# A change to a kernel

A Trainium2 kernel in Tile for eight cores. Each change is traced through the code before it is run; then its result is given, and at the end why.

## The reference

~~~python
import jax, jax.numpy as jnp
from jax import lax
import numpy as np
D_MODEL = 1024
BATCH = 1
SEQ = 2048
DEPTH = 1
N_META = 16
MIX_WIDTH = 2 * D_MODEL
DN_HEAD_DIM = 128
DN_WIDTH = D_MODEL
DN_HEADS = DN_WIDTH // DN_HEAD_DIM
DN_CONV = 4
CHUNK = 64
SC_WIDTH = MIX_WIDTH - DN_WIDTH
SC_CONV = 3
EPS = 1e-6
SPLITS = (
    3 * DN_WIDTH,
    4 * DN_WIDTH,
    4 * DN_WIDTH + DN_HEADS,
    4 * DN_WIDTH + 2 * DN_HEADS,
    4 * DN_WIDTH + 2 * DN_HEADS + SC_WIDTH,
    4 * DN_WIDTH + 2 * DN_HEADS + 2 * SC_WIDTH,
    4 * DN_WIDTH + 2 * DN_HEADS + 3 * SC_WIDTH,
)
IN_COLS = 4 * DN_WIDTH + 2 * DN_HEADS + 4 * SC_WIDTH
kernel_name = "hymba_gdn_shortconv_hybrid"
def rmsnorm(x, gain):
    xf = x.astype(jnp.float32)
    y = xf * lax.rsqrt(jnp.mean(xf * xf, axis=-1, keepdims=True) + EPS)
    return (y * gain.astype(jnp.float32)).astype(x.dtype)
def l2norm(x):
    return x * lax.rsqrt(jnp.sum(x * x, axis=-1, keepdims=True) + EPS)
def causal_dwconv(x, w):
    K = w.shape[0]
    L = x.shape[1]
    xp = jnp.pad(x, ((0, 0), (K - 1, 0), (0, 0)))
    y = xp[:, 0:L, :] * w[0]
    for j in range(1, K):
        y = y + xp[:, j:j + L, :] * w[j]
    return y
def chunk_gated_delta_rule(q, k, v, g, beta):
    Bsz, L, H, dk = q.shape
    dv = v.shape[-1]
    N = L // CHUNK
    def to_chunks(t):
        t = t.reshape((Bsz, N, CHUNK, H) + t.shape[3:])
        return jnp.moveaxis(t, 3, 1)
    q, k, v, g, beta = (to_chunks(t) for t in (q, k, v, g, beta))
    g = jnp.cumsum(g, axis=-1)
    idx = jnp.arange(CHUNK)
    causal = idx[:, None] >= idx[None, :]
    strict = idx[:, None] > idx[None, :]
    decay = jnp.exp(jnp.where(causal, g[..., :, None] - g[..., None, :], -jnp.inf))
    kk = jnp.einsum('bhnid,bhnjd->bhnij', k, k)
    a_low = jnp.where(strict, beta[..., :, None] * kk * decay, 0.0)
    tmat = a_low + jnp.eye(CHUNK, dtype=a_low.dtype)
    u = lax.linalg.triangular_solve(tmat, v * beta[..., None], left_side=True, lower=True, unit_diagonal=True)
    w = lax.linalg.triangular_solve(tmat, k * (beta * jnp.exp(g))[..., None], left_side=True, lower=True, unit_diagonal=True)
    qk = jnp.einsum('bhnid,bhnjd->bhnij', q, k) * decay
    q_dec = q * jnp.exp(g)[..., None]
    g_last = g[..., -1]
    k_dec = k * jnp.exp(g_last[..., None] - g)[..., None]
    xs = tuple(jnp.moveaxis(t, 2, 0) for t in (u, w, qk, q_dec, k_dec, jnp.exp(g_last)))
    def step(S, inp):
        u_c, w_c, qk_c, qd_c, kd_c, gl_c = inp
        v_new = u_c - jnp.einsum('bhcd,bhde->bhce', w_c, S)
        o = jnp.einsum('bhcd,bhde->bhce', qd_c, S) + jnp.einsum('bhij,bhje->bhie', qk_c, v_new)
        S = S * gl_c[..., None, None] + jnp.einsum('bhcd,bhce->bhde', kd_c, v_new)
        return S, o
    S0 = jnp.zeros((Bsz, H, dk, dv), jnp.float32)
    _, o = lax.scan(step, S0, xs)
    o = jnp.moveaxis(o, 0, 2)
    return jnp.moveaxis(o, 1, 3).reshape(Bsz, L, H, dv)
def hybrid_layer(x, norm_g, w_in, dn_conv_w, dn_A_log, dn_dt_bias, dn_out_g, sc_conv_w, w_out):
    Bsz, L, _ = x.shape
    f32 = jnp.float32
    h = rmsnorm(x, norm_g)
    p = h @ w_in
    qkv, dn_z, dn_a, dn_b, sc_b, sc_c, sc_h, sc_z = jnp.split(p, SPLITS, axis=-1)
    qkv = jax.nn.silu(causal_dwconv(qkv, dn_conv_w)).astype(f32)
    q, k, v = jnp.split(qkv, 3, axis=-1)
    q = l2norm(q.reshape(Bsz, L, DN_HEADS, DN_HEAD_DIM)) * (DN_HEAD_DIM ** -0.5)
    k = l2norm(k.reshape(Bsz, L, DN_HEADS, DN_HEAD_DIM))
    v = v.reshape(Bsz, L, DN_HEADS, DN_HEAD_DIM)
    g = -jnp.exp(dn_A_log.astype(f32)) * jax.nn.softplus(dn_a.astype(f32) + dn_dt_bias.astype(f32))
    beta = jax.nn.sigmoid(dn_b.astype(f32))
    pad_front = (-N_META) % CHUNK
    pad_back = (-(pad_front + L)) % CHUNK
    def padt(t):
        return jnp.pad(t, ((0, 0), (pad_front, pad_back)) + ((0, 0),) * (t.ndim - 2))
    o = chunk_gated_delta_rule(padt(q), padt(k), padt(v), padt(g), padt(beta))[:, pad_front:pad_front + L]
    o = rmsnorm(o, dn_out_g) * jax.nn.silu(dn_z.astype(f32).reshape(Bsz, L, DN_HEADS, DN_HEAD_DIM))
    o_dn = o.reshape(Bsz, L, DN_WIDTH).astype(x.dtype)
    y = sc_b * causal_dwconv(sc_c * sc_h, sc_conv_w)
    o_sc = (y * jax.nn.silu(sc_z)).astype(x.dtype)
    mix = jnp.concatenate([o_dn, o_sc], axis=-1)
    return x + mix @ w_out
def setup_float32(seed: int = 0) -> dict:
    key = jax.random.key(0)
    ks = jax.random.split(key, 12)
    x = jax.random.normal(ks[0], (BATCH, SEQ, D_MODEL), jnp.float32)
    meta_tokens = jax.random.normal(ks[1], (N_META, D_MODEL), jnp.float32)
    norm_g = 1.0 + 0.02 * jax.random.normal(ks[2], (DEPTH, D_MODEL), jnp.float32)
    w_in = jax.random.normal(ks[3], (DEPTH, D_MODEL, IN_COLS), jnp.float32) * (D_MODEL ** -0.5)
    dn_conv_w = jax.random.normal(ks[4], (DEPTH, DN_CONV, 3 * DN_WIDTH), jnp.float32) * (DN_CONV ** -0.5)
    dn_A_log = jnp.log(jax.random.uniform(ks[5], (DEPTH, DN_HEADS), jnp.float32, 1.0, 16.0))
    dt = jnp.exp(jax.random.uniform(ks[6], (DEPTH, DN_HEADS), jnp.float32, np.log(1e-3), np.log(1e-1)))
    dn_dt_bias = dt + jnp.log(-jnp.expm1(-dt))
    dn_out_g = 1.0 + 0.02 * jax.random.normal(ks[7], (DEPTH, DN_HEAD_DIM), jnp.float32)
    sc_conv_w = jax.random.normal(ks[8], (DEPTH, SC_CONV, SC_WIDTH), jnp.float32) * (SC_CONV ** -0.5)
    w_out = jax.random.normal(ks[9], (DEPTH, MIX_WIDTH, D_MODEL), jnp.float32) * (MIX_WIDTH ** -0.5)
    final_g = 1.0 + 0.02 * jax.random.normal(ks[10], (D_MODEL,), jnp.float32)
    return {"x": x, "meta_tokens": meta_tokens, "norm_g": norm_g, "w_in": w_in,
            "dn_conv_w": dn_conv_w, "dn_A_log": dn_A_log, "dn_dt_bias": dn_dt_bias,
            "dn_out_g": dn_out_g, "sc_conv_w": sc_conv_w, "w_out": w_out, "final_g": final_g}
def reference_float32(x, meta_tokens, norm_g, w_in, dn_conv_w, dn_A_log, dn_dt_bias, dn_out_g, sc_conv_w, w_out, final_g):
    Bsz = x.shape[0]
    meta = jnp.broadcast_to(meta_tokens[None].astype(x.dtype), (Bsz, N_META, D_MODEL))
    h = jnp.concatenate([meta, x], axis=1)
    for l in range(DEPTH):
        h = hybrid_layer(h, norm_g[l], w_in[l], dn_conv_w[l], dn_A_log[l], dn_dt_bias[l],
                         dn_out_g[l], sc_conv_w[l], w_out[l])
    return rmsnorm(h[:, N_META:], final_g)
_drawn_inputs = setup_float32
def setup_float32(seed=0):
    import zlib
    import numpy as np
    out = dict(_drawn_inputs(seed))
    spreads = {}
    factors = {'meta_tokens': 3.271, 'norm_g': 2.956, 'dn_out_g': 7.781, 'final_g': 2.921}
    for name, (base, spread) in spreads.items():
        noise = np.random.default_rng([zlib.crc32(name.encode()), seed]).standard_normal(out[name].shape)
        drawn = base * np.exp(spread * noise) if base else spread * noise
        out[name] = __import__('jax').numpy.asarray(drawn.astype(out[name].dtype))
    for name, factor in factors.items():
        out[name] = (out[name] * factor).astype(out[name].dtype)
    return out
def setup_inputs():
    return {k: jnp.asarray(v).astype(jnp.bfloat16) for k, v in setup_float32(0).items()}
def reference(**inputs):
    out = reference_float32(**{k: v.astype(jnp.float32) for k, v in inputs.items()})
    return jax.tree.map(lambda v: v.astype(jnp.bfloat16), out)
~~~

## The kernel

This version passes the check below. Parts that the changes do not touch are left out, as marked.

~~~python
import numpy as np
import ml_dtypes
import concourse.bass as bass
from concourse import mybir
from concourse.libnrt import PhysicalAddress, physical_to_logical_core_id
from concourse.replica_groups import get_dma_mask_from_physical
BF = mybir.dt.bfloat16
F32 = mybir.dt.float32
ALU = mybir.AluOpType
ACTF = mybir.ActivationFunctionType
GROUP = [list(range(8))]
D = 1024
NM = 16
NT = 17
POS = NT * 128
EPS = 1e-6
# ... lines 17 to 20 left out
def _consts():
    i = np.arange(128)
    ident = np.eye(128, dtype=np.float32)
    cum = (i[:, None] <= i[None, :]).astype(np.float32)
    strict = np.where(i[None, :] > i[:, None], 0.0, NEG).astype(np.float32)
    incl = np.where(i[None, :] >= i[:, None], 0.0, NEG).astype(np.float32)
    m1t = ((i[None, :] == i[:, None] + 1) & (i[:, None] % 2 == 0)).astype(np.float32)
    lev = []
    for b in LEVELS[:-1]:
        kb, ib = i[:, None] // b, i[None, :] // b
        lev.append(((kb + 1 == ib) & (kb % 2 == 0)).astype(np.float32))
    bf = np.concatenate([ident, strict, incl, m1t] + lev, axis=1)
    return bf.astype(ml_dtypes.bfloat16), cum
# ... lines 34 to 40 stand in the diff
        self.chains.append([prio, 0.0, None, gen])
    def run(self):
        while self.chains:
            ok = []
            for c in self.chains:
                if c[2] is not None and c[2] in self.ev:
                    c[1] = max(c[1], self.ev[c[2]])
                    c[2] = None
                if c[2] is None:
                    ok.append(c)
# ... lines 51 to 61 left out
            if r[0] == "wait":
# ... lines 63 to 83 left out
def kernel(tc, ins, outs):
    nc = tc.nc
    out = outs[0]
    V, S, P, T = nc.vector, nc.scalar, nc.gpsimd, nc.tensor
    x, w_in, w_out = ins["x"], ins["w_in"], ins["w_out"]
    pid = nc.partition_id()
# ... lines 90 to 99 left out
    ):
        xo = big.tile([128, 2, D], BF, name="xo")
        nc.sync.dma_start(out=xo[:, 0, :], in_=x[0, bass.ds(pid * 128, 128), :])
        C = big.tile([128, cbf.shape[1]], BF, name="C")
# ... lines 104 to 107 left out
        ident = C[:, 0:128]
# ... lines 109 to 115 left out
        wqkv = big.tile([128, 3, 8, 128], BF, name="wqkv", tag="wqkv")
# ... lines 117 to 133 left out
        ones1 = big.tile([128, 1], BF, name="ones1")
        V.memset(ones1[:], 1.0)
        mhalf = big.tile([128, 4], F32, name="mhalf")
        V.memset(mhalf[:], -0.5)
        eb = big.tile([128, 1], F32, name="eb")
        V.memset(eb[:], EPS)
        hm = big.tile([128, 8, 128], BF, name="hm", tag="hm")
# ... lines 141 to 144 left out
        def rsq(a):
            p, n = a.shape
            P.tensor_scalar(a, a, EPS, None, ALU.add)
            P.tensor_tensor(a, a, mhalf[0:p, 0:n], ALU.pow)
        def stats(src, n):
            ss = work.tile([128, 1], F32, name="ss", bufs=3)
            xs = work.tile([128, D], BF, name="xs", tag="xs", bufs=3)
# ... lines 152 to 154 left out
        def scaled(src, n, st):
            xs, ss = st
# ... lines 157 to 162 left out
        def bank(shape, name):
            tag = BT[bank_n[0] % 6]
            bank_n[0] += 1
            return ps.tile(shape, F32, name=name, tag=tag, bufs=2)
        def transp(xs, n, k0, k1):
            pt = bank([128, 4, 128], "pt")
# ... lines 169 to 178 left out
        pp = ps.tile([128, 24], F32, name="pp", tag="s", bufs=1)
# ... lines 180 to 185 left out
        sp = big.tile([128, 2, NT], F32, name="sp")
        def exchange(dst, src):
            with tc.collective(replica_groups=GROUP, shared_outs=[dst], sems=1) as cc:
                cc.remote_dma_broadcast_einops(dst, src, remote_sem=cc.sems[0], rearrange="R p S c -> S p R c")
                cc.wait_inc(cc.sems[0], 16, acquire=[dst])
        bc = []
        xss = {0: xs0}
        with tc.collective(replica_groups=GROUP, shared_outs=[hx[0][:], hx[1][:]], sems=len(PIECES)) as cc:
            for n, (i, k0, k1) in enumerate(PIECES):
                if i not in xss:
                    xss[i] = scaled(xo[:, i, :], 128, st1)
                pt = transp(xss[i], 128, k0, k1)
                V.tensor_tensor(hmine[i][:, k0:k1, :], pt[:, 0:k1 - k0, :],
                                gT[:, k0:k1].unsqueeze(2).to_broadcast([128, k1 - k0, 128]), ALU.mult)
                cc.remote_dma_broadcast_einops(
                    hx[i][:, :, k0:k1, :].rearrange("p r k t -> p r (k t)"),
                    hmine[i][:, k0:k1, :].rearrange("p k t -> p (k t)"),
                    remote_sem=cc.sems[n], repeat="R p c -> S p R c")
                bc.append(cc.last_trigger)
# ... lines 205 to 210 stand in the diff
        for k in range(8):
            T.matmul(pt[:, k, :], lhsT=xs[:NM, k * 128:(k + 1) * 128], rhs=ident[0:NM, 0:NM], start=True, stop=True)
        V.tensor_tensor(hm[:, :, 112:128], pt[:], gT[:].unsqueeze(2).to_broadcast([128, 8, NM]), ALU.mult)
        pab = ps.tile([128, 3, 16], F32, name="pab", tag="o", bufs=1)
        for i in range(3):
            for k in range(8):
                T.matmul(pab[:, i, :], lhsT=hmine[i][:, k, :] if i < 2 else hm[:, k, :], rhs=wab[:, k, :], start=(k == 0), stop=(k == 7))
        V.tensor_copy(abm[:].rearrange("p s i h -> p i h s"), pab[:].rearrange("p i (h s) -> p i h s", h=2))
        exchange(abr[:].rearrange("p r i h -> p r (i h)"), abm[:].rearrange("p s i h -> p s (i h)"))
        def params():
            pp = ps.tile([128, 24], F32, name="pp2", tag="s", bufs=1)
# ... lines 222 to 227 stand in the diff
            V.tensor_scalar(na[:], na[:], -1.0, None, ALU.mult)
        def late(o, i_, n=2):
            after(nc.sync.dma_start(out=o, in_=i_), bc[n])
        cum = big.tile([128, 128], F32, name="cum")
        late(cum[:], cf32_d[:, :])
        wz = big.tile([128, 8, 128], BF, name="wz")
        late(wz[:], wv[:, :, bass.ds(pid * 128 + 3072, 128)], 4)
        wsc = big.tile([128, 4, 8, 128], BF, name="wsc")
        for s in (1, 2, 0, 3):
            late(wsc[:, s], wv[:, :, bass.ds(pid * 128 + 4112 + s * 1024, 128)], 4)
        late(C[:, 512:], cbf_d[:, 512:], 4)
        wo = big.tile([128, 16, D], BF, name="wo")
# ... lines 240 to 242 left out
        fg = big.tile([128, D], BF, name="fg")
        late(fg[:], ins["final_g"][:].unsqueeze(0).to_broadcast([128, D]), 4)
        qk = big.tile([128, 2, POS], BF, name="qk")
        vT = big.tile([128, POS], BF, name="vT")
        P.memset(qk[:, :, 0:112], 0.0)
        P.memset(vT[:, 0:112], 0.0)
        pre = [big.tile([128, 3 + NM + 2048], BF, name=f"pre{s}", tag=f"pre{s}") for s in range(3)]
        for s in range(3):
            P.memset(pre[s][:, 0:3], 0.0)
        G = big.tile([128, 2, NT], F32, name="G")
        g = big.tile([128, NT], F32, name="g")
        def gates_g():
            for h, sc, bi in ((0, 1.0, hdf[:, 1:2]), (1, -1.0, 0.0)):
                S.activation(sp[:, h, 0:1], abr[:, 0, 2, h:h + 1], ACTF.Softplus, scale=sc, bias=bi)
                S.activation(sp[:, h, 1:17].rearrange("p (i r) -> p r i", i=2), abr[:, :, 0:2, h], ACTF.Softplus, scale=sc, bias=bi)
            V.tensor_scalar(g[:], sp[:, 0, :], na[:], None, ALU.mult)
        def gates_cum():
            pg = ps.tile([128, 2, NT], F32, name="pg", tag="s", bufs=1)
# ... lines 261 to 267 stand in the diff
            return hx[w // 2][:, 4 * (w % 2):4 * (w % 2) + 4, k, :]
        def gproj(w, wi, dst_ps):
            for k in range(8):
                rhs = hm[:, k, 112:128] if wi == 0 else rhs_of(wi, k)
                T.matmul(dst_ps, lhsT=w[:, k, :], rhs=rhs, start=(k == 0), stop=(k == 7))
                if wi:
                    yield (0.263, ())
            if wi == 0:
                yield (0.2, ())
        def drain(gen):
            for _ in gen:
# ... lines 279 to 295 stand in the diff
                if wi:
# ... lines 297 to 308 stand in the diff
                if not one:
                    lag.remove(one)
        def squares(wi):
            t0, n = span(wi)
            lo, hi = (0, 128) if wi == 0 else (112 + t0, 112 + t0 + n)
# ... lines 314 to 324 stand in the diff
            drain(gproj(wz, wi, pz[:]))
            S.activation(zs[:, 512 * (wi - 1):512 * wi], pz[:], ACTF.Silu)
        pend = []
        pms = {}
        for n, (i, k0, k1) in enumerate(PIECES[:3]):
            if n == 2:
                params()
                pm0 = ps.tile([128, 3, 16], F32, name="pm0", tag="s", bufs=1)
                for s in (2, 1, 0):
                    drain(gproj(wqkv[:, s], 0, pm0[:, s, :]))
            for wi in (1, 2):
                for s in (2, 1, 0):
                    if k0 == 0:
                        pms[wi, s] = bank([128, 512], "pm")
                    for k in range(k0, k1):
                        T.matmul(pms[wi, s][:], lhsT=wqkv[:, s, k, :], rhs=rhs_of(wi, k), start=(k == 0), stop=(k == 7))
        gates_g()
        for s in (2, 1, 0):
            conv(0, s, pm0[:, s, :])
# ... lines 344 to 413 stand in the diff
                pb = fbank("pb")
# ... lines 415 to 482 stand in the diff
            V.tensor_scalar(e[:, 0, :], e[:, 0, :], -0.5 * float(np.log(128.0)), None, ALU.add)
# ... lines 484 to 490 stand in the diff
            S.activation(s2[:], e[:, 1, :], ACTF.Exp)
            V.tensor_scalar(s2[:], s2[:], -1.0, None, ALU.mult)
# ... lines 493 to 509 stand in the diff
                self.gi, self.cs, self.n = gi, cs, len(cs)
                self.np = 0
            def t(self, name):
                return name if self.n > 1 else name + "_0"
            @property
            def b(self):
# ... lines 516 to 522 left out
            def ps(self, shape, name):
                if self.n > 1:
                    return ps.tile(shape, F32, name=name, tag="dA" if self.gi % 2 else "dB", bufs=2)
                self.np += 1
                return ps.tile(shape, F32, name=name, tag="so"[self.np % 2], bufs=1)
        def chain(G_):
# ... lines 529 to 564 stand in the diff
                pk = dp([128, 2, 256], "pk")
                for m in range(h, h + m2):
                    c = cs[m]
                    T.matmul(pk[:, m - h, :], lhsT=qk[:, 1, c * 128:(c + 1) * 128], rhs=qk[:, :, c * 128:(c + 1) * 128],
                             start=True, stop=True)
                V.scalar_tensor_tensor(nT[:, h:h + m2, :], pk[:, 0:m2, 128:256], -1.0, D1[:, h:h + m2, :], ALU.mult, ALU.mult)
                V.tensor_tensor(kq[:, h:h + m2, 1, :], pk[:, 0:m2, 0:128], D2[:, h:h + m2, :], ALU.mult)
                yield (0.26, [("D", 0.35), ("D", 0.35)] if h or n == 1 else (), [] if h or n == 1 else [("D", 0.7)])
            nTb = {}
            def mask(b, eng):
                nTb[b] = work.tile([128, n, 128], BF, name="nTb", tag=G_.t("nTb"), bufs=6 if n > 1 else 3)
                eng.tensor_tensor(nTb[b][:], nT[:], levm[b].unsqueeze(1).to_broadcast([128, n, 128]), ALU.mult)
            XX = work.tile([128, 2, n, 128], BF, name="XX", tag=G_.t("XX"), bufs=G_.b)
            V.tensor_tensor(XX[:, 1, 0:n, :], nT[:, 0:n, :], m1t.unsqueeze(1).to_broadcast([128, n, 128]), ALU.mult)
            V.tensor_tensor(XX[:, 1, 0:n, :], XX[:, 1, 0:n, :], ident.unsqueeze(1).to_broadcast([128, n, 128]), ALU.add)
            yield ("bg", f"init{G_.gi}", [("D", 0.34 * f), ("D", 0.34 * f)])
            mask(2, V)
            yield ("bg", f"m{G_.gi}_2", [("D", 0.34 * f)])
            mask(4, V)
            yield ("bg", f"m{G_.gi}_4", [("D", 0.34 * f)])
            mask(8, P)
            yield ("bg", f"m{G_.gi}_8", [("P", 1.1 * f)])
            vn = work.tile([128, n, 2, 128], BF, name="vn", tag=G_.t("vn"), bufs=G_.b)
            for h in range(0, n, 2):
                m2 = min(2, n - h)
                pt = dp([128, 2, 256], "ptk")
                for m in range(h, h + m2):
# ... lines 592 to 599 stand in the diff
            yield ("wait", f"init{G_.gi}")
            px = dp([128, 4, 128], "px")
            for m in range(n):
                T.matmul(px[:, m, :], lhsT=XX[:, 1, m, :], rhs=ident, start=True, stop=True)
            S.copy(XX[:, 0, 0:n, :], px[:, 0:n, :])
            yield (0.26 * f, [("A", 0.48 * f)])
            vX0 = XX[:]
            for b in LEVELS:
                if n == 1 and b >= NM:
                    break
                nb = 64 // b
                Y = yfull[b, G_.gi % 2]
# ... lines 612 to 618 left out
                else:
                    yield ("wait", f"m{G_.gi}_{b}")
# ... lines 621 to 627 left out
                pz = dp([128, 2, 4, 64], "pz2")
# ... lines 629 to 638 left out
                src = pz[:, :, 0:n, :].rearrange("p s c (m b) -> p s (c m) b", b=b)
# ... lines 640 to 651 left out
            for h in range(0, n, 2):
                m2 = min(2, n - h)
                pa = dp([128, 2, 256], "pa")
                for m in range(h, h + m2):
                    T.matmul(pa[:, m - h, :], lhsT=uw[:, m, 1, :], rhs=kq[:, m, :, :], start=True, stop=True)
                S.copy(at[:, h:h + m2, :], pa[:, 0:m2, 0:128])
                V.tensor_tensor(qe[:, h:h + m2, :], pa[:, 0:m2, 128:256],
                                qd[:, h * 128:(h + m2) * 128].rearrange("p (c d) -> p c d", d=128), ALU.add)
                yield (0.26, [("A", 0.34)], [("D", 0.34)])
            G_.kq, G_.uw, G_.at, G_.qe = kq, uw, at, qe
            yield ("sig", f"uw{G_.gi}")
        Sbs = {}
# ... lines 664 to 670 stand in the diff
                        T.matmul(pS, lhsT=G_.kq[:, m, 0, :], rhs=G_.uw[:, m, 0, :], start=True, stop=(c == 0))
# ... lines 672 to 684 stand in the diff
                m = m0 + j
                T.matmul(po[:, j, :], lhsT=G_.kq[:, m, 1, :], rhs=G_.uw[:, m, 0, :], start=True, stop=False)
                T.matmul(po[:, j, :], lhsT=G_.qe[:, m, :], rhs=Sbs[c0 + j][:], start=False, stop=True)
            so = work.tile([128, 2], F32, name="so", bufs=4)
            og = work.tile([128, 2, 128], BF, name="og", bufs=3)
            for j in range(w):
                S.activation(og[:, j, :], po[:, j, :], ACTF.Square, scale=float(128 ** -0.5), accum_out=so[:, j:j + 1])
            yield (0.13 * w, [("A", 0.25 * w)])
            rsq(so[:, 0:w])
            yield (0, [("P", 0.8)])
            for j in range(w):
                S.activation(og[:, j, :], po[:, j, :], ACTF.Copy, scale=so[:, j:j + 1])
            yield (0, [("A", 0.25 * w)])
            for j in range(w):
                T.matmul(po[:, 2 + j, :], lhsT=og[:, j, :], rhs=ident, start=True, stop=True)
            i, s0 = (c0 - 1) // 8, (c0 - 1) % 8
            V.scalar_tensor_tensor(mixd[i][:, s0:s0 + w, :], po[:, 2:2 + w, :], dog,
# ... lines 702 to 709 stand in the diff
                yield from one
        g0 = Grp(0, [0])
        gs = [Grp(1 + i, list(range(1 + 4 * i, 5 + 4 * i))) for i in range(4)]
        def chain2(a, b):
# ... lines 714 to 729 stand in the diff
~~~

## The check

Each version is built for the chip and then run in the instruction-level simulator with its race detector on. The run must end, and the outputs must be finite and agree with the reference within bounds. A version can fail by a data race, a semaphore race, a deadlock, NaN or inf, wrong values, a read of memory that it has not written, or a refusal by the build. The simulator fills memory that was never written with NaN and refuses most reads of bytes that still belong to an earlier tile. Tile gives a tile its slot at its first write; tiles of one tag take their slots in the order in which the code first writes them, while other ready work may be reordered; a deadlock over slots is found when the kernel is built.

## Change 1, to the kernel above

~~~diff
--- before.py
+++ after.py
@@ -34,7 +34,7 @@
 class Sched:
     def __init__(self):
         self.t = 0.0
-        self.eng = {"A": 0.0, "D": 0.0, "P": 0.0, "X": 0.0}
+        self.eng = {"A": 3.0, "D": 4.0, "P": 0.0, "X": 0.0}
         self.ev = {}
         self.chains = []
     def add(self, prio, gen):
@@ -205,6 +205,7 @@
             for n, (i, k0, k1) in enumerate(PIECES):
                 cc.wait_inc(cc.sems[n], 16, acquire=[hx[i][:, :, k0:k1, :]])
         prT = big.tile([128, 24], F32, name="prT")
+        prh = big.tile([128, 12], F32, name="prh")
         dog = prT[:, 23:24]
         xs = scaled(xm[:], NM, stm)
         pt = ps.tile([128, 8, NM], F32, name="ptm", tag="s", bufs=1)
@@ -222,6 +223,7 @@
             T.matmul(pp[:], lhsT=pr[:], rhs=ident[0:24, 0:24], start=True, stop=True)
             V.tensor_copy(prT[:, 8:20], pp[:, 8:20])
             V.tensor_scalar(prT[:, 20:23], pp[:, 20:23], 0.5, None, ALU.mult)
+            V.tensor_scalar(prh[:], pp[:, 8:20], 0.5, None, ALU.mult)
             V.tensor_copy(prT[:, 23:24], pp[:, 23:24])
             V.tensor_copy(hdf[:], hd[:])
             S.activation(na[:], hdf[:, 0:1], ACTF.Exp)
@@ -261,7 +263,6 @@
             T.matmul(pg[:, 0, :], lhsT=cum[:], rhs=g[:], start=True, stop=True)
             T.matmul(pg[:, 1, :], lhsT=onesf[:], rhs=g[:], start=True, stop=True)
             V.tensor_copy(G[:], pg[:])
-        pss = ps.tile([128, 2, NT], F32, name="pss", tag="o", bufs=1)
         zs = big.tile([128, 2048], BF, name="zs")
         def rhs_of(wi, k):
             w = wi - 1
@@ -279,17 +280,21 @@
                 pass
         def span(wi):
             return (0, NM) if wi == 0 else (NM + 512 * (wi - 1), 512)
-        taps = lambda s: [prT[:, 8 + 3 * j + s:9 + 3 * j + s] for j in range(4)]
+        def taps(s, wi):
+            src, o = (prT, 8) if wi < 3 else (prh, 0)
+            return [src[:, o + 3 * j + s:o + 1 + 3 * j + s] for j in range(4)]
         lag = []
         def conv(wi, s, pm):
             t0, n = span(wi)
+            step_conv()
             S.copy(pre[s][:, 3 + t0:3 + t0 + n], pm[:, 0:n])
-            cv = work.tile([128, 512], BF, name="cv", tag="cv", bufs=5)
-            tp = taps(s)
+            cv = work.tile([128, 512], BF, name="cv", tag="cv", bufs=6)
+            tp = taps(s, wi)
             S.activation(cv[:, 0:n], pm[:, 0:n], ACTF.Copy, scale=tp[3])
             if wi:
-                c0 = work.tile([128, 512], BF, name="c0", tag="cv", bufs=5)
+                c0 = work.tile([128, 512], BF, name="c0", tag="cv", bufs=6)
                 P.tensor_tensor(c0[:, 0:n], pre[s][:, t0:t0 + n], tp[0].to_broadcast([128, n]), ALU.mult)
+            dst = (qk[:, s, :] if s < 2 else vT[:])[:, 112 + t0:112 + t0 + n]
             def tap(j):
                 V.scalar_tensor_tensor(cv[:, 0:n], pre[s][:, t0 + j:t0 + j + n], tp[j], cv[:, 0:n], ALU.mult, ALU.add)
             def fin():
@@ -297,12 +302,21 @@
                     V.tensor_tensor(cv[:, 0:n], cv[:, 0:n], c0[:, 0:n], ALU.add)
                 else:
                     tap(0)
-                dst = (qk[:, s, :] if s < 2 else vT[:])[:, 112 + t0:112 + t0 + n]
                 S.activation(dst, cv[:, 0:n], ACTF.Silu)
                 if s == 0:
                     pend.append(squares(wi))
-            lag.append([lambda: tap(2), lambda: tap(1), fin])
-            step_conv()
+            def fin_add():
+                P.tensor_tensor(cv[:, 0:n], cv[:, 0:n], c0[:, 0:n], ALU.add)
+            def fin_silu():
+                silu_half(dst, cv[:])
+                if s == 0:
+                    pend.append(squares(wi))
+            lag.append([lambda: tap(2), lambda: tap(1)] + ([fin] if wi < 3 else [fin_add, fin_silu]))
+            lag[-1].pop(0)()
+        def silu_half(dst, src, scale=1.0):
+            th = work.tile([128, 512], F32, name="th", bufs=1)
+            S.activation(th[:], src, ACTF.Tanh, scale=scale)
+            V.scalar_tensor_tensor(dst, th[:], 1.0, src, ALU.add, ALU.mult)
         def step_conv():
             for one in list(lag):
                 one.pop(0)()
@@ -314,11 +328,11 @@
             sqk = work.tile([128, 2, 512], BF, name="sqk", tag="xs", bufs=3)
             V.tensor_tensor(sqk[:, :, 0:hi - lo], qk[:, :, lo:hi], qk[:, :, lo:hi], ALU.mult)
             return sqk, lo, hi
-        def ssq(args):
+        def ssq(args, pss, c_off):
             sqk, lo, hi = args
             for c in range(lo // 128, hi // 128):
                 for s in range(2):
-                    T.matmul(pss[:, s, c:c + 1], lhsT=sqk[:, s, c * 128 - lo:(c + 1) * 128 - lo], rhs=ones1[:],
+                    T.matmul(pss[:, s, c - c_off:c - c_off + 1], lhsT=sqk[:, s, c * 128 - lo:(c + 1) * 128 - lo], rhs=ones1[:],
                              start=True, stop=True)
         def z_window(wi):
             pz = bank([128, 512], "pz")
@@ -344,70 +358,77 @@
         for wi in (1, 2):
             for s in (2, 1, 0):
                 conv(wi, s, pms[wi, s])
-        for wi in (3, 4):
-            for s in (2, 1, 0):
-                pm = bank([128, 512], "pm")
-                drain(gproj(wqkv[:, s], wi, pm[:]))
-                conv(wi, s, pm)
-            if wi == 4:
+        for wi in (1, 2):
+            step_conv()
+            z_window(wi)
+        step_conv()
+        gates_cum()
+        def qkv_chain():
+            for wi in (3, 4):
+                for s in (2, 1, 0):
+                    pm = fbank("pm")
+                    yield from gproj(wqkv[:, s], wi, pm[:])
+                    conv(wi, s, pm)
+                    yield (0, (), [("A", 1.6), ("D", 2.0), ("P", 2.2)])
+            for wi in (3, 4):
+                pz = fbank("pz")
+                yield from gproj(wz, wi, pz[:])
+                silu_half(zs[:, 512 * (wi - 1):512 * wi], pz[:], 0.5)
                 step_conv()
-                step_conv()
-            z_window(2 * wi - 5)
-            if wi == 3:
-                for _ in range(2):
-                    ssq(pend.pop(0))
-                gates_cum()
-            else:
-                ssq(pend.pop(0))
-                ssq(pend.pop(0))
-            z_window(2 * wi - 4)
+                if wi == 4:
+                    step_conv()
+                    step_conv()
+                yield (0, (), [("A", 1.1), ("D", 2.0)])
+            assert not lag and len(pend) == 2
+            yield ("bg", "sqB", [("D", 0.7)])
         mixc = [big.tile([128, 8, 128], BF, name=f"mixc{i}", tag=f"mixc{i}") for i in range(2)]
-        mixall = big.tile([128, 3, 8, 128], BF, name="mixall", tag="wqkv")
-        mixd = [mixall[:, 0], mixall[:, 1]]
+        mixd = []
         mixcr = [big.tile([128, 8, 128], BF, name=f"mixcr{i}", tag=f"hmine{i}") for i in range(2)]
-        mixdr = [big.tile([128, 8, 128], BF, name="mixdr0", tag="hm")[:], mixall[:, 2]]
+        mixdr = []
+        blk = []
         fin = [nc.dram_tensor(f"fin{i}", [8, 128, D], BF) for i in range(2)]
-        blk = tc.collective(replica_groups=GROUP, sems=6, shared_outs=[
-            mixcr[0][:], mixcr[1][:], mixdr[0], mixdr[1], fin[0][:, :, :], fin[1][:, :, :]])
-        cx = blk.__enter__()
-        def exch(k, dst, src):
-            inc = cx.remote_dma_broadcast_einops(dst, src, remote_sem=cx.sems[k], rearrange="R p S c -> S p R c")
-            cx.wait_inc(cx.sems[k], inc, acquire=[dst])
+        def exch(n, dst, src):
+            inc = blk[1].remote_dma_broadcast_einops(dst[:], src[:], remote_sem=blk[1].sems[n], rearrange="R p S c -> S p R c")
+            blk[1].wait_inc(blk[1].sems[n], inc, acquire=[dst[:]])
         def gather(i, of):
-            total = 0
             for arm in tc.SwitchCoreId([mybir.EngineType.Pool], n=256):
                 chip = int(arm) % 128 // 8 * 8
                 me = arm.logical % 8
                 by_rank = {physical_to_logical_core_id(chip + k, arm.node_id_4) % 8: chip + k for k in range(8)}
                 to = PhysicalAddress.from_phys(by_rank[0], node_id=arm.node_id_4)
                 masks = [get_dma_mask_from_physical(by_rank[r], by_rank[0]) for r in range(8)]
-                cx.remote_dma(fin[i][me], of, remote_sem=cx.sems[4 + i], pid=to.pnc, routing_id=to.rid,
+                blk[1].remote_dma(fin[i][me], of, remote_sem=blk[1].sems[4 + i], pid=to.pnc, routing_id=to.rid,
                               dma_engine_mask=masks[me])
                 if me == 0:
-                    cx.wait_inc(cx.sems[4 + i], sum(bin(m).count("1") for m in masks), acquire=[fin[i][:, :, :]])
+                    blk[1].wait_inc(blk[1].sems[4 + i], sum(bin(m).count("1") for m in masks), acquire=[fin[i][:, :, :]])
             with tc.If(pid == 0):
-                nc.sync.dma_start(out=out[0, i * 1024:(i + 1) * 1024, :], in_=fin[i][:, :, :].rearrange("r p c -> (r p) c"))
-        hf = [big.tile([128, D], F32, name=f"hf{i}", tag=f"pre{i + 1}") for i in range(2)]
-        ch = big.tile([128, 2 + NM + 2048], BF, name="ch", tag="pre0")
+                nc.sync.dma_start(out=out[0, 1024 * i:1024 * (i + 1), :], in_=fin[i][:, :, :].rearrange("r p c -> (r p) c"))
         def fbank(name):
             return ps.tile([128, 512], F32, name=name, tag="mm", bufs=2)
         def mixc_at(wi):
             w = wi - 1
             return mixc[w // 2][:, 4 * (w % 2):4 * (w % 2) + 4, :].rearrange("p s t -> p (s t)")
         def sc_chain():
+            ch = big.tile([128, 2 + NM + 2048], BF, name="ch", tag="pre0")
+            mixd.extend(big.tile([128, 8, 128], BF, name=f"mixd{i}", tag=("hm", "pre2")[i]) for i in range(2))
             P.memset(ch[:, 0:2], 0.0)
-            for wi in range(5):
+            mixdr.extend(big.tile([128, 8, 128], BF, name=f"mixdr{i}", tag=("wqkv", "wz")[i]) for i in range(2))
+            blk.append(tc.collective(replica_groups=GROUP, sems=6, shared_outs=[
+                *(m[:] for m in mixcr + mixdr), *(f[:, :, :] for f in fin)]))
+            blk.append(blk[0].__enter__())
+            yield ("sig", "blk")
+            def chb(wi):
                 t0, n = span(wi)
                 pc = fbank("pc")
                 yield from gproj(wsc[:, 1], wi, pc[:, 0:n])
-                scc = work.tile([128, 512], BF, name="scc", tag="cv", bufs=5)
+                scc = work.tile([128, 512], BF, name="scc", tag="cv", bufs=6)
                 S.copy(scc[:, 0:n], pc[:, 0:n])
                 ph = fbank("ph")
                 yield from gproj(wsc[:, 2], wi, ph[:, 0:n])
                 V.tensor_tensor(ch[:, 2 + t0:2 + t0 + n], ph[:, 0:n], scc[:, 0:n], ALU.mult)
                 if wi == 0:
-                    continue
-                y = work.tile([128, 512], BF, name="y", tag="cv", bufs=5)
+                    return
+                y = work.tile([128, 512], BF, name="y", tag="cv", bufs=6)
                 V.tensor_scalar(y[:], ch[:, t0:t0 + n], prT[:, 20:21], None, ALU.mult)
                 for j in range(1, 3):
                     V.scalar_tensor_tensor(y[:], ch[:, t0 + j:t0 + j + n], prT[:, 20 + j:21 + j], y[:], ALU.mult, ALU.add)
@@ -415,68 +436,66 @@
                 yield from gproj(wsc[:, 0], wi, pb[:])
                 V.tensor_tensor(mixc_at(wi), pb[:], y[:], ALU.mult)
                 yield (0, (), [("D", 3.0), ("A", 0.5)])
-            yield ("sig", "schb")
-            for wi in range(1, 5):
-                pz = fbank("pzz")
-                yield from gproj(wsc[:, 3], wi, pz[:])
-                th = work.tile([128, 512], BF, name="th", bufs=1)
-                S.activation(th[:], pz[:], ACTF.Tanh, scale=0.5)
-                V.scalar_tensor_tensor(th[:], th[:], 1.0, pz[:], ALU.add, ALU.mult)
-                P.tensor_tensor(mixc_at(wi), mixc_at(wi), th[:], ALU.mult)
-                yield (0, (), [("D", 0.7), ("A", 0.5), ("P", 1.1)])
-                if wi in (2, 4):
-                    i = wi // 2 - 1
-                    exch(i, mixcr[i][:], mixc[i][:])
-                    if wi == 2:
-                        yield ("sig", "mixcr0")
-            for i in range(2):
-                for q in range(2):
-                    pw = yield from out_half(mixcr[i], 1, q)
-                    V.tensor_tensor(hf[i][:, q * 512:(q + 1) * 512], pw[:], xo[:, i, q * 512:(q + 1) * 512], ALU.add)
-                    yield (0, (), [("D", 0.6)])
-                yield ("sig", f"osc{i}")
-        def out_half(mr, s, q):
-            pw = fbank("pw")
-            for r in range(8):
-                T.matmul(pw[:], lhsT=mr[:, r, :], rhs=wo[:, s * 8 + r, q * 512:(q + 1) * 512],
-                         start=(r == 0), stop=(r == 7))
+            yield from chb(0)
+            for half in range(2):
+                for wi in (1 + 2 * half, 2 + 2 * half):
+                    yield from chb(wi)
+                for wi in (1 + 2 * half, 2 + 2 * half):
+                    pz = fbank("pzz")
+                    yield from gproj(wsc[:, 3], wi, pz[:])
+                    th = work.tile([128, 512], F32, name="th", bufs=1)
+                    S.activation(th[:], pz[:], ACTF.Tanh, scale=0.5)
+                    V.scalar_tensor_tensor(th[:], th[:], 1.0, pz[:], ALU.add, ALU.mult)
+                    P.tensor_tensor(mixc_at(wi), mixc_at(wi), th[:], ALU.mult)
+                    yield (0, (), [("D", 0.7), ("A", 0.5), ("P", 1.1)])
+                exch(half, mixcr[half], mixc[half])
+        def out_chain(i):
+            yield ("wait", f"mixd{i}")
+            hg = big.tile([128, D], F32, name=f"hg{i}", tag="pre1")
+            ss = work.tile([128, 2], F32, name="ss2", bufs=3)
+            of = work.tile([128, D], BF, name="of", tag="xs", bufs=3)
+            for q in range(2):
+                cols = slice(q * 512, (q + 1) * 512)
+                pw = fbank("pw")
+                T.matmul(pw[:], lhsT=ident, rhs=xo[:, i, cols], start=True, stop=False)
                 yield (0.263, ())
-            return pw
-        def out_chain():
-            for i in range(2):
-                yield ("wait", f"osc{i}")
-                yield ("wait", f"mixd{i}")
-                yield (0, [("X", 3.0)])
-                h = hf[i]
-                for q in range(2):
-                    pw = yield from out_half(mixdr[i], 0, q)
-                    V.tensor_tensor(h[:, q * 512:(q + 1) * 512], pw[:], h[:, q * 512:(q + 1) * 512], ALU.add)
-                    yield (0, (), [("D", 0.6)])
-                ss = work.tile([128, 1], F32, name="ss", bufs=3)
-                of = work.tile([128, D], BF, name="of", tag="xs", bufs=3)
-                S.activation(of[:], h[:], ACTF.Square, scale=1.0 / 32, accum_out=ss[:])
-                yield (0, [("D", 0.6), ("A", 1.1)])
-                rsq(ss[:])
-                yield (0, [("P", 0.8)])
-                V.scalar_tensor_tensor(of[:], h[:], ss[:], fg[:], ALU.mult, ALU.mult)
-                gather(i, of[:])
-                yield (0, (), [("D", 1.2)])
+                for r in range(16):
+                    mr = mixcr[i] if r < 8 else mixdr[i]
+                    T.matmul(pw[:], lhsT=mr[:, r % 8, :], rhs=wo[:, (r + 8) % 16, cols], start=False, stop=(r == 15))
+                    yield (0.263, ())
+                S.activation(of[:, cols], pw[:], ACTF.Square, scale=1.0 / 32, accum_out=ss[:, q:q + 1])
+                V.tensor_tensor(hg[:, cols], pw[:], fg[:, cols], ALU.mult)
+                yield (0, (), [("A", 0.57), ("D", 0.6)])
+            a = ss[:, 0:1]
+            P.tensor_scalar(a, a, ss[:, 1:2], EPS, ALU.add, ALU.add)
+            P.tensor_tensor(a, a, mhalf[:, 0:1], ALU.pow)
+            V.tensor_scalar(of[:, 0:512], hg[:, 0:512], a, None, ALU.mult)
+            S.activation(of[:, 512:], hg[:, 512:], ACTF.Copy, scale=a)
+            gather(i, of[:])
         gd = {}
-        def gates_chain():
-            def sm(name, shape=(128, NT)):
-                gd[name] = big.tile(list(shape), F32, name=name)
-                return gd[name]
-            lnr = sm("lnr", (128, 2, NT))
-            yield (0, [("X", 2.5)])
+        def gates_chain(h):
+            c0, c1 = (0, 9) if h == 0 else (9, NT)
+            n = c1 - c0
+            gd[h] = {}
+            def sm(name, shape=None, dt=F32):
+                gd[h][name] = big.tile(shape or [128, n], dt, name=f"{name}{h}")
+                return gd[h][name]
+            lnr = sm("lnr", [128, 2, n])
+            if h == 0:
+                yield (0, [("X", 2.5)])
+                pss = ps.tile([128, 2, n], F32, name="pssA", tag="o", bufs=1)
+            else:
+                yield ("wait", "sqB")
+                pss = fbank("pssB")[:, 0:2 * n].rearrange("p (s c) -> p s c", s=2)
             while pend:
-                ssq(pend.pop(0))
-            S.activation(lnr[:], pss[:], ACTF.Ln, bias=eb[:])
-            Gc, Gt = G[:, 0, :], G[:, 1, :]
-            e = sm("e", (128, 2, NT))
-            ehl = gd["ehl"] = big.tile([128, 2, 2, NT], BF, name="ehl")
+                ssq(pend.pop(0), pss, c0)
+            S.activation(lnr[:], pss[:, :, :], ACTF.Ln, bias=eb[:])
+            Gc, Gt, spb = G[:, 0, c0:c1], G[:, 1, c0:c1], sp[:, 1, c0:c1]
+            e = sm("e", [128, 2, n])
+            ehl = sm("ehl", [128, 2, 2, n], BF)
             b1 = sm("b1")
             gb = sm("gb")
-            V.tensor_tensor(gb[:], Gc, sp[:, 1, :], ALU.subtract)
+            V.tensor_tensor(gb[:], Gc, spb, ALU.subtract)
             V.scalar_tensor_tensor(e[:, 1, :], lnr[:, 1, :], -0.5, gb[:], ALU.mult, ALU.add)
             V.scalar_tensor_tensor(b1[:], lnr[:, 1, :], -0.5, Gc, ALU.mult, ALU.subtract)
             V.scalar_tensor_tensor(e[:, 0, :], lnr[:, 0, :], -0.5, Gc, ALU.mult, ALU.add)
@@ -484,7 +503,12 @@
             V.tensor_copy(ehl[:, 0], e[:])
             V.tensor_tensor(ehl[:, 1], e[:], ehl[:, 0], ALU.subtract)
             yield (0.2, [("A", 1.6), ("D", 0.9)])
-            yield ("sig", "gates")
+            pt = ps.tile([4 * n, 128], F32, name="pet", tag="s", bufs=1)
+            T.matmul(pt[:], lhsT=ehl[:].rearrange("p t s c -> p (t s c)"), rhs=ident, start=True, stop=True)
+            eT = sm("eT", [4 * n, 128], BF)
+            V.tensor_copy(eT[:], pt[:])
+            yield (0.1, [("D", 0.3)])
+            yield ("sig", f"gates{h}")
             tmp = sm("tmp")
             V.tensor_tensor(tmp[:], Gt, b1[:], ALU.add)
             s2 = sm("s2")
@@ -493,17 +517,24 @@
             skd = sm("skd")
             S.activation(skd[:], tmp[:], ACTF.Exp)
             beta = sm("beta")
-            S.activation(beta[:], sp[:, 1, :], ACTF.Exp, scale=-1.0)
+            S.activation(beta[:], spb, ACTF.Exp, scale=-1.0)
             gl = sm("gl")
             S.activation(gl[:], Gt, ACTF.Exp)
             yield (0, (), [("A", 0.4)])
+        sel = []
+        for n in (9, 8):
+            sel.append(big.tile([4 * n, 2 * n], BF, name=f"sel{n}"))
+            V.tensor_tensor(sel[-1][:], ident[0:4 * n, 0:2 * n], ident[0:4 * n, 2 * n:4 * n], ALU.add)
         yfull = {}
         for b in LEVELS:
             for par in range(2):
                 yt = big.tile([128, 4, 128], BF, name=f"yf{b}_{par}")
                 P.memset(yt[:], 0.0)
                 yfull[b, par] = yt
-        Sf = big.tile([128, 128], F32, name="Sf")
+                if b == 64:
+                    yfull[b, 1] = yt
+                    break
+        Sf = big.tile([128, 128], F32, name="Sf", tag="cum")
         V.memset(Sf[:], 0.0)
         class Grp:
             def __init__(self, gi, cs):
@@ -529,36 +560,36 @@
             cs, n, dp = G_.cs, G_.n, G_.ps
             p0, p1, W = cs[0] * 128, (cs[-1] + 1) * 128, n * 128
             f = n / 4
-            yield ("wait", "gates")
-            ehl, b1, skd, s2, beta = gd["ehl"], gd["b1"], gd["skd"], gd["s2"], gd["beta"]
+            gh = int(G_.gi > 2)
+            yield ("wait", f"gates{gh}")
+            eT, b1, skd, s2, beta = (gd[gh][k] for k in ("eT", "b1", "skd", "s2", "beta"))
+            co, nh = (0, 9) if gh == 0 else (9, 8)
             pe1 = dp([128, 4, 128], "pe1")
             T.matmul(pe1[:, 0:n, :], lhsT=ident, rhs=strict.unsqueeze(1).to_broadcast([128, n, 128]), start=True, stop=False,
                      skip_group_check=True)
             for m, c in enumerate(cs):
-                for t in range(2):
-                    T.matmul(pe1[:, m, :], lhsT=ehl[:, t, 1, c:c + 1].to_broadcast([128, 128]), rhs=ident,
-                             start=False, stop=(t == 1), skip_group_check=True)
+                T.matmul(pe1[:, m, :], lhsT=sel[gh][:, nh + c - co:nh + c - co + 1].to_broadcast([4 * nh, 128]), rhs=eT[:],
+                         start=False, stop=True, skip_group_check=True)
             D1 = work.tile([128, n, 128], BF, name="D1", tag=G_.t("D1"), bufs=G_.b)
             for m, c in enumerate(cs):
-                S.activation(D1[:, m, :], pe1[:, m, :], ACTF.Exp, bias=b1[:, c:c + 1])
-            yield (0.8 * f, (), [("A", 1.0 * f)])
+                S.activation(D1[:, m, :], pe1[:, m, :], ACTF.Exp, bias=b1[:, c - co:c - co + 1])
+            yield (0.53 * f, (), [("A", 1.0 * f)])
             pe2 = dp([128, 4, 128], "pe2")
             for m, c in enumerate(cs):
-                for t in range(2):
-                    T.matmul(pe2[:, m, :], lhsT=ehl[:, t, 0, c:c + 1].to_broadcast([128, 128]), rhs=ident,
-                             start=(m == 0 and t == 0), stop=(t == 1), skip_group_check=True)
+                T.matmul(pe2[:, m, :], lhsT=sel[gh][:, c - co:c - co + 1].to_broadcast([4 * nh, 128]), rhs=eT[:],
+                         start=(m == 0), stop=True, skip_group_check=True)
             F = work.tile([128, W], BF, name="F", tag=G_.t("F"), bufs=G_.b3)
             S.activation(F[:, 0:W], pe2[:, 0:n, :].rearrange("p c t -> p (c t)"), ACTF.Exp)
             qd = F
             P.tensor_tensor(qd[:, 0:W], qk[:, 0, p0:p1], F[:, 0:W], ALU.mult)
-            yield (0.53 * f, [("A", 0.48 * f)], [("P", 1.1 * f)])
+            yield (0.26 * f, [("A", 0.48 * f)], [("P", 1.1 * f)])
             nT = work.tile([128, n, 128], BF, name="nT", tag=G_.t("nT"), bufs=G_.b)
             kq = work.tile([128, n, 2, 128], BF, name="kq", tag=G_.t("kq"), bufs=G_.b4)
             T.matmul(pe2[:, 0:n, :], lhsT=ident, rhs=incl.unsqueeze(1).to_broadcast([128, n, 128]), start=False, stop=True,
                      skip_group_check=True)
             D2 = work.tile([128, n, 128], BF, name="D2", tag=G_.t("D2"), bufs=G_.b)
             for m, c in enumerate(cs):
-                S.activation(D2[:, m, :], pe2[:, m, :], ACTF.Exp, bias=b1[:, c:c + 1])
+                S.activation(D2[:, m, :], pe2[:, m, :], ACTF.Exp, bias=b1[:, c - co:c - co + 1])
             yield (0.26 * f, [("A", 1.0 * f)])
             for h in range(0, n, 2):
                 m2 = min(2, n - h)
@@ -592,8 +623,8 @@
                     c = cs[m]
                     T.matmul(pt[:, m - h, 0:128], lhsT=qk[:, 1, c * 128:(c + 1) * 128], rhs=ident, start=True, stop=True)
                     T.matmul(pt[:, m - h, 128:256], lhsT=vT[:, c * 128:(c + 1) * 128], rhs=ident, start=True, stop=True)
-                    S.activation(vn[:, m, 0, :], pt[:, m - h, 128:256], ACTF.Copy, scale=beta[:, c:c + 1])
-                c = cs[h]
+                    S.activation(vn[:, m, 0, :], pt[:, m - h, 128:256], ACTF.Copy, scale=beta[:, c - co:c - co + 1])
+                c = cs[h] - co
                 V.tensor_tensor(vn[:, h:h + m2, 1, :], pt[:, 0:m2, 0:128], s2[:, c:c + m2].unsqueeze(2).to_broadcast([128, m2, 128]), ALU.mult)
                 V.tensor_tensor(kq[:, h:h + m2, 0, :], pt[:, 0:m2, 0:128], skd[:, c:c + m2].unsqueeze(2).to_broadcast([128, m2, 128]), ALU.mult)
                 yield (0.26, (), [("A", 0.5), ("D", 0.7)])
@@ -664,7 +695,7 @@
         def scan_chain(groups):
             for G_ in groups:
                 yield ("wait", f"uw{G_.gi}")
-                gl = gd["gl"]
+                gl, co = (gd[0]["gl"], 0) if G_.gi < 3 else (gd[1]["gl"], 9)
                 for m, c in enumerate(G_.cs):
                     if c < NT - 1:
                         pS = ps.tile([128, 128], F32, name="pS", tag="so"[c % 2] if c > 8 else "s", bufs=1)[:]
@@ -672,13 +703,15 @@
                         if c > 0:
                             T.matmul(pS, lhsT=G_.at[:, m, :], rhs=Sbs[c][:], start=False, stop=True)
                         Sb = work.tile([128, 128], BF, name="Sb", bufs=8)
-                        V.scalar_tensor_tensor(Sb[:], Sf[:], gl[:, c:c + 1], pS, ALU.mult, ALU.add)
-                        V.scalar_tensor_tensor(Sf[:], Sf[:], gl[:, c:c + 1], pS, ALU.mult, ALU.add)
+                        V.scalar_tensor_tensor(Sb[:], Sf[:], gl[:, c - co:c - co + 1], pS, ALU.mult, ALU.add)
+                        V.scalar_tensor_tensor(Sf[:], Sf[:], gl[:, c - co:c - co + 1], pS, ALU.mult, ALU.add)
                         Sbs[c + 1] = Sb
                         yield (0.13, [("D", 0.27)], [("D", 0.27)])
                     yield ("sig", f"S{c}")
+        left = [8, 8]
         def o_unit(G_, m0, w, tag, bufs):
             c0 = G_.cs[m0]
+            yield ("wait", "blk")
             yield ("wait", f"S{c0 + w - 2}")
             po = ps.tile([128, 4, 128], F32, name="po", tag=tag, bufs=bufs)
             for j in range(w):
@@ -702,8 +735,10 @@
                                    zs[:, (c0 - 1) * 128:(c0 - 1 + w) * 128].rearrange("p (c t) -> p c t", t=128),
                                    ALU.mult, ALU.mult)
             yield (0.07 * w, [("D", 0.2 * w)])
-            if s0 + w == 8:
+            left[i] -= w
+            if left[i] == 0:
                 exch(2 + i, mixdr[i], mixd[i])
+                yield (0, [("X", 4.0)])
                 yield ("sig", f"mixd{i}")
         def seq(*chains):
             for one in chains:
@@ -714,16 +749,16 @@
             yield from chain(a)
             yield from chain(b)
         sched = Sched()
-        sched.add(0, gates_chain())
+        sched.add(0, gates_chain(0))
+        sched.add(0, gates_chain(1))
         sched.add(1, scan_chain([g0] + gs))
         sched.add(2, seq(*(o_unit(o, m0, 2, "o", 1) for o in gs[0:2] for m0 in (0, 2))))
-        for m0, w, gi, tag in ((0, 2, 2, "dA"), (2, 2, 2, "dA"), (0, 2, 3, "dB"), (2, 1, 3, "dB"), (3, 1, 3, "mm")):
+        for m0, w, gi, tag in ((0, 2, 2, "dA"), (2, 2, 2, "dA"), (0, 2, 3, "dB"), (2, 1, 3, "dB"), (3, 1, 3, "dA")):
             sched.add(2.1, o_unit(gs[gi], m0, w, tag, 2))
         sched.add(3, chain2(gs[0], gs[2]))
         sched.add(4, chain2(gs[1], gs[3]))
         sched.add(3.5, chain(g0))
-        sched.add(5, out_chain())
-        sched.add(6, sc_chain())
+        sched.add(6, seq(qkv_chain(), sc_chain(), out_chain(0), out_chain(1)))
         sched.run()
-        blk.__exit__(None, None, None)
+        blk[0].__exit__(None, None, None)
         ms.__exit__(None, None, None)
~~~

### Trace

1. The diff, hunk by hunk.
 - `Sched.eng`: the start values of "A" and "D".
 - `prh` [128,12] F32 added. `params` writes it as `pp[:, 8:20]` times 0.5.
 - `pss` on tag "o" leaves the top level. It becomes `pssA` (tag "o") and `pssB` (an `fbank`).
 - `taps(s, wi)` picks `prT` or `prh`. `conv` steps first, tag "cv" goes from 5 to 6 bufs, and wi >= 3 ends with `fin_add`, `fin_silu`. `silu_half` is new, with tile `th` in F32, bufs=1.
 - `ssq` takes the target and a column offset.
 - Windows 3 and 4 of qkv and z move into `qkv_chain`.
 - `mixd`, `mixdr`, `ch`, `hg` take the tags hm, pre2, wqkv, wz, pre0, pre1. The collective opens inside `sc_chain`, which signals "blk".
 - `sc_chain` runs by halves, and `out_chain(i)` sums 17 matmuls in one bank.
 - Gates are split at chunk 9, with `eT`, `sel` and the tag "s" tile `pet`.
 - `yfull[64,1]` is shared, and `Sf` is on tag "cum".
 - `chain` and `scan_chain` index by `c - co`; `left` counts chunks; the sched adds change.

2. `prh`. Taps are columns 8+3j+s of `prT`, 8 to 19. In `prh` they are 3j+s, 0 to 11. `params` writes `prh` at n == 2, before any conv at wi >= 3. Its operands are one PSUM input and an immediate on VectorE, which is legal.

3. Is the qkv silu right? With halved taps, `cv` holds x/2, since `c0`, tap 2, tap 1 and the scaled copy all use `tp` from `prh`. `silu_half(dst, cv[:])` gives (tanh(x/2)+1)·x/2, which is x·sigmoid(x). This closes.

4. Do the six cv slots suffice? Each late conv takes `cv` and `c0`, and tap 2 runs at once. The next three `step_conv` calls run tap 1, `fin_add` and `fin_silu`, each before the new allocation. At conv n, conv n-3 has ended, so three convs live with at most two slots each: at most 6. After (4, s=0) the z loop gives 1 + 3 steps and 3 are needed; `lag` is empty and `pend` holds squares(3) and squares(4), so the assert holds. Before the chains, (2, s=0) needs 2 more steps and gets 3.

5. Gate columns. Half 0 takes squares 0, 1, 2: columns [0,128), [128,640), [640,1152), chunks 0 to 8, n = 9. Half 1 takes chunks 9 to 16 with offset 9, columns 0 to 7. Could `gates_chain(0)` pop a late square? It resumes after X 2.5, while the first late square needs at least three 8-matmul projections at 0.263 each. That closes.

6. `sel` and `eT`. Rows of `eT` are t·2n + s·n + c. `sel` column s·n+c has ones at rows s·n+c and 2n+s·n+c, so the matmul adds the high and low parts. D1 uses column nh+c-co (s=1), pe2 uses c-co (s=0). For c=16: columns 15 and 7 of 16, in bounds. `start=(m == 0)` clears the bank's bits and later columns overwrite clear bits, as the Trainium skill's PSUM page states.

7. Reused tags. `mixd[0]` shares "hm" while `chb(0)` still reads `hm[:, k, 112:128]`; Tile gives the slot at the first write, which must wait for hm's readers, and the chb matmuls do not need `mixd`. `wqkv` and `wz` are last read in `qkv_chain`, which `seq` finishes before `sc_chain`. `hg` is 4096 bytes against 2067·2 = 4134 in pre1. `cum` is last read in `gates_cum`, traced before `Sf` is set.

8. Slots of Sb (8). Can Sb[9] wait on Sb[1], whose `o_unit` reader waits on "blk"? That reader needs tag "o" and group operands, not Sb[9], and `qkv_chain` and "blk" do not use tag "s", on which pS at c=8 may hold up `pet` of half 1; the traced order on each engine, which could also close a cycle, is not followed here. No cycle shows in these operands and tags. The depths `b`, `b3`, `b4` are left out.

9. `out_chain`. r < 8 pairs `mixcr` with wo rows 8 to 15, and r >= 8 pairs `mixdr` with rows 0 to 7; ident times `xo` gives the residual. The two partial squares are added, then EPS, then pow. `left` reaches 0 after 8 chunks: 2+2+2+2, and 2+2+2+1+1. Every `o_unit` waits on "blk", so `mixd` and `mixdr` exist by then.

10. Is the z silu right? Windows 1 and 2 go through `z_window`: `S.activation(zs[...], pz[:], ACTF.Silu)`, so `zs[:, 0:1024]` is silu(z). Windows 3 and 4 run `silu_half(zs[:, 512 * (wi - 1):512 * wi], pz[:], 0.5)`. There th = tanh(z/2) and the result is (th + 1)·z. Since silu(z) = (z/2)(1 + tanh(z/2)), this is 2·silu(z). Example: z = 2 gives tanh(1) = 0.762 and 3.52, against silu(2) = 1.76.

11. Is that factor taken back? In the shortconv branch the same form is paid for by `prT[:, 20:23]` times 0.5. For `zs` the only printed reader is the `o_unit` product with `dog`, and `prT[:, 23:24]` is a plain copy. `wz` is the same tile for all four windows, and `wo` serves both halves, so no scaling of them can suit both. `rsq(so)` acts before the product. Thus `mixd[1]`, chunks 9 to 16, carries twice its value.

12. Does the final norm hide it? The bank sums `xo`, the shortconv part and the doubled part, so only one term is doubled and the direction of the row changes. With dn_out_g near 7.8 that term is comparable with the residual or larger. Tokens 1024 to 2047 are clearly off while finite.

13. Weighing. Steps 2 to 9 leave no sure race or deadlock; hidden slot depths and the space total leave some doubt. The doubled `zs` in windows 3 and 4 is certain on every schedule. The forecast is a run that ends with finite, wrong values in the second half of the sequence.

Verdict before the run: it gives wrong values (chance of passing: 4 in 100).

### Result

The version gave wrong values.

~~~text
AssertionError: relative error 1.789543e-01 > 2e-2
assert 0.17895431855128646 < 0.02
~~~

## Trying a fix

Steps 10 to 12 found this fault: windows 3 and 4 of zs hold 2·silu(z), and nothing halves them. The message's 1.789543e-01 is the relative error from the doubled DeltaNet term in tokens 1024 to 2047, and 2e-2 is the bound. Halving those two windows repairs it.

~~~diff
--- before.py
+++ after.py
@@ -375,4 +375,6 @@
                 yield from gproj(wz, wi, pz[:])
                 silu_half(zs[:, 512 * (wi - 1):512 * wi], pz[:], 0.5)
+                zw = zs[:, 512 * (wi - 1):512 * wi]
+                V.tensor_scalar(zw, zw, 0.5, None, ALU.mult)
                 step_conv()
                 if wi == 4:
~~~

The factor 0.5 turns (1 + tanh(z/2))·z into silu(z), exactly in bf16 for normal values, before any o_unit reads zs. Windows 1 and 2 stay as they are. The patch adds two VectorE instructions and no tile, slot or semaphore, so space is unchanged. The late qkv taps and the shortconv taps are already halved. The remaining risk is a second numerical fault hidden beneath the large error. Chance of passing: 92 in 100.

The patched version passed the check.

The run passed, so halving the two windows removed the error beyond the bound, and no second fault showed in the simulator; the patched version was not run on a chip. It cures the fault: `zs` now holds silu(z) in all four windows, and `qkv_chain` keeps its Tanh form. It costs two more VectorE instructions. The factor could also be applied inside `silu_half` for the call with scale 0.5.

## Why change 1 failed

The rule is the identity silu(z) = (z/2)(1 + tanh(z/2)), checked on the code. `silu_half` leaves out the half, so either its source must already be halved, as `cv` is through `prh`, or its result must be halved later. The raw `pz` is not halved, and change 1 halves nothing after it. Before the change all four windows of `zs` came from `z_window` with `ACTF.Silu`, so the plain `dog` fitted both halves. A chip would be harmed too, since the same instructions compute the same doubled product (not run).

The trace in hindsight. The forecast before the run was right. Step 10 decided it, with steps 11 and 12 showing that nothing downstream takes the factor back.

Step 8 left the depths `b`, `b3`, `b4` open, and step 13 the space total. The patched version keeps those lines and adds no tile, so its run settles both for the simulator. Step 12's "comparable with the residual or larger" was an estimate; the runs confirm only that the doubling pushed the error over the bound.

To carry over. When an activation is replaced by an unhalved tanh form, follow the factor 2 to each reader and check that a compensating half applies exactly where that form is used. Where only some windows take the form, a factor common to all windows cannot serve.
